# A change to a kernel

A Trainium2 kernel in Tile. Each change is traced through the code before it is run; then its result is given, and at the end why.

## The inputs

From the reference program:

~~~python
D_MODEL = 1024
BATCH = 1
SEQ = 1024
DEPTH = 2
CTX_LEN = 256
GRID_W = 64
ROPE_THETA = 10000.0
EPS = 1e-6
NEG_INF = -1e30
F32 = jnp.float32
ATTN_BLOCK = 128
MLA_HEADS = 4
MLA_Q_LORA = 256
MLA_KV_LORA = 256
MLA_NOPE = 128
MLA_ROPE = 64
MLA_V = 128
CMLP_GROUPS = 4
CMLP_GROUP_DIM = 128
CMLP_CHUNK = 128
CMLP_WIDTH = CMLP_GROUPS * CMLP_GROUP_DIM
RET_HEADS = 4
RET_QK = 64
RET_V = 128
RET_CHUNK = 128
RET_QK_W = RET_HEADS * RET_QK
RET_V_W = RET_HEADS * RET_V
SWA_Q_HEADS = 8
SWA_KV_HEADS = 2
SWA_HEAD_DIM = 64
SWA_WINDOW = 128
SWA_BLOCK = 128
SWA_Q_W = SWA_Q_HEADS * SWA_HEAD_DIM
SWA_KV_W = SWA_KV_HEADS * SWA_HEAD_DIM
FFN_HIDDEN = -(-8 * D_MODEL // (3 * 256)) * 256
AB_KV_WIDTH = MLA_KV_LORA + MLA_ROPE
AB_IN = AB_KV_WIDTH + MLA_Q_LORA + 2 * CMLP_WIDTH
AB_OUT = MLA_HEADS * MLA_V + CMLP_WIDTH
CD_KV_WIDTH = RET_QK_W + RET_V_W + 2 * SWA_KV_W
CD_IN = CD_KV_WIDTH + RET_QK_W + RET_V_W + SWA_Q_W
CD_OUT = RET_V_W + SWA_Q_W
N_EVEN = (DEPTH + 1) // 2
def setup_inputs(seed: int = 0) -> dict:
    key = jax.random.key(seed)
    ks = iter(jax.random.split(key, 32))
    D = D_MODEL
    def nrm(shape, s):
        return jax.random.normal(next(ks), shape, F32) * s
    decay_logit = jnp.asarray(np.log(2.0 ** (5 + np.arange(RET_HEADS)) - 1.0), dtype=F32)
    return dict(
        x=nrm((BATCH, SEQ, D), 1.0),
        c=nrm((BATCH, D), 1.0),
        ctx=nrm((BATCH, CTX_LEN, D), 1.0),
        c_ctx=nrm((D,), 1.0),
        ada_w=nrm((DEPTH, D, 6 * D), 0.5 * D ** -0.5),
        ada_b=nrm((DEPTH, 6 * D), 0.02),
        norm_mix=1.0 + nrm((DEPTH, D), 0.02),
        norm_ffn=1.0 + nrm((DEPTH, D), 0.02),
        norm_final=1.0 + nrm((D,), 0.02),
        ffn_in=nrm((DEPTH, D, 2 * FFN_HIDDEN), D ** -0.5),
        ffn_out=nrm((DEPTH, FFN_HIDDEN, D), FFN_HIDDEN ** -0.5),
        ab_in=nrm((N_EVEN, D, AB_IN), D ** -0.5),
        ab_out=nrm((N_EVEN, AB_OUT, D), AB_OUT ** -0.5),
        mla_q_norm=1.0 + nrm((N_EVEN, MLA_Q_LORA), 0.02),
        mla_kv_norm=1.0 + nrm((N_EVEN, MLA_KV_LORA), 0.02),
        mla_wq_b=nrm((N_EVEN, MLA_Q_LORA, MLA_HEADS * (MLA_NOPE + MLA_ROPE)), MLA_Q_LORA ** -0.5),
        mla_wkv_b=nrm((N_EVEN, MLA_KV_LORA, MLA_HEADS * (MLA_NOPE + MLA_V)), MLA_KV_LORA ** -0.5),
        cmlp_v_norm=1.0 + nrm((N_EVEN, CMLP_WIDTH), 0.02),
        cmlp_ws=nrm((N_EVEN, CMLP_GROUPS, CMLP_CHUNK, CMLP_CHUNK), CMLP_CHUNK ** -0.5),
        cmlp_bs=1.0 + nrm((N_EVEN, CMLP_GROUPS, CMLP_CHUNK), 0.02),
        cd_in=nrm((N_ODD, D, CD_IN), D ** -0.5),
        cd_out=nrm((N_ODD, CD_OUT, D), CD_OUT ** -0.5),
        ret_decay_fwd=decay_logit + nrm((N_ODD, RET_HEADS), 0.05),
        ret_decay_bwd=decay_logit + nrm((N_ODD, RET_HEADS), 0.05),
        ret_norm=1.0 + nrm((N_ODD, RET_V_W), 0.02),
        swa_sink=nrm((N_ODD, SWA_Q_HEADS), 0.5),
    )
def setup_inputs(seed=0):
    import zlib
    import numpy as np
    out = dict(_drawn_inputs(seed))
    spreads = {}
    factors = {'norm_mix': 7.396,
     'norm_ffn': 6.637,
     'norm_final': 3.012,
     'mla_q_norm': 8.0,
     'mla_kv_norm': 8.0,
     'mla_wq_b': 3.489,
     'cmlp_v_norm': 8.0,
     'cmlp_bs': 8.0,
     'ret_norm': 8.0,
     'swa_sink': 8.0}
    for name, (base, spread) in spreads.items():
        noise = np.random.default_rng([zlib.crc32(name.encode()), seed]).standard_normal(out[name].shape)
        drawn = base * np.exp(spread * noise) if base else spread * noise
        out[name] = jnp.asarray(drawn.astype(out[name].dtype))
    for name, factor in factors.items():
        out[name] = (out[name] * factor).astype(out[name].dtype)
    return out
~~~

## The kernel

This version passes the check below. Parts that the changes do not touch are left out, as marked.

~~~python
import math
from contextlib import ExitStack
import numpy as np
import concourse.bass as bass
import concourse.tile as tile
from concourse import mybir
from concourse.masks import make_identity
F32 = mybir.dt.float32
F32R = mybir.dt.float32r
BF16 = mybir.dt.bfloat16
AF = mybir.ActivationFunctionType
ALU = mybir.AluOpType
AX = mybir.AxisListType
PSUM = bass.MemoryType.PSUM
DRAM = bass.MemoryType.DRAM
P = 128
D = 1024
KB = D // P
SEQ = 1024
CTX = 256
HID = 2816
NJ = HID // P
EPS = 1e-6
NEG = -1e30
CH = [(0, 512), (512, 512), (1024, 256)]
MLA_SCALE = (128 + 64) ** -0.5
SWAP = [(i + 16) % 32 for i in range(32)]
SHIFT_M, SCALE_M, GATE_M, SHIFT_F, SCALE_F, GATE_F = range(6)
def f32(ap):
    return ap.bitcast(F32)
def dit(ctx, tc, A, out):
    nc = tc.nc
    es = ExitStack
    sy, ac, ve, po = nc.sync, nc.scalar, nc.vector, nc.gpsimd
    te = nc.tensor
    def pool(stack, name, bufs=1, space=None, side=None):
        kw = dict(name=name, bufs=bufs, reuse_waits="tile")
        if side is not None:
            kw["side"] = side
        if space is not None:
            kw["space"] = space
        if space == DRAM:
            kw.pop("reuse_waits")
        return stack.enter_context(tc.tile_pool(**kw))
    uid = [0]
    def T(p, shape, tag, dt=F32, bufs=None):
        uid[0] += 1
        kw = {} if bufs is None else dict(bufs=bufs)
        return p.tile(list(shape), dt, tag=tag, name=f"{tag}_{uid[0]}", **kw)
    cst = pool(ctx, "cst")
    t2p = [None]
    dram = pool(ctx, "dram", space=DRAM)
    act = pool(ctx, "act")
    sAda = es()
    pada = pool(sAda, "pada", side="right")
# ... lines 56 to 80 left out
    def split(hi, lo, src, heng="act", leng="dve"):
        if heng == "act":
            ac.activation(hi, src, AF.Identity)
        else:
            ve.tensor_copy(hi, src)
        if leng == "dve":
            ve.tensor_tensor(lo, src, f32(hi), op=ALU.subtract)
        else:
            po.tensor_tensor(lo, src, f32(hi), op=ALU.subtract)
# ... lines 90 to 99 left out
        if (l, typ) not in mods:
# ... lines 101 to 107 left out
    def ada_scale(l, typ, s, b0, b1):
        if typ in (SCALE_M, SCALE_F):
            g = col("nmix" if typ == SCALE_M else "nffn", 16)[:, l * KB + b0 : l * KB + b1]
            ve.scalar_tensor_tensor(s, s, 1.0, g.unsqueeze(2).to_broadcast(list(s.shape)), op0=ALU.add, op1=ALU.mult)
    def ada_block(l, typ, b, whichs):
        blk = typ * KB + b
        if (l, typ) not in parts:
            parts[l, typ] = T(cst, [P, KB, 2, 2], f"pt_{l}{typ}")
        for h in range(2):
            w = T(pada, [P, 512], "adaw", bufs=2)
            with tc.issue_after(mark[0]):
# ... lines 119 to 129 left out
        ve.tensor_tensor(s, s, ada_cols(l, typ, 0, KB).to_broadcast([P, KB, n]), op=ALU.add)
        ada_scale(l, typ, s, 0, KB)
    ada_pending = []
    mark = [None]
    def ada_bg(n):
        for _ in range(min(n, len(ada_pending))):
            ada_pending.pop(0)()
    def ada_queue(l, typ, whichs):
        for b in range(KB):
            ada_pending.append(lambda b=b: ada_block(l, typ, b, whichs))
        ada_pending.append(lambda: ada_finish(l, typ, len(whichs)))
    class Rms:
# ... lines 142 to 150 left out
        def add(self, src):
            n = self.n
            self.count += 1
            if self.ps is not None:
                sq = t2k()
                self.last = ac.activation(sq[:, :n], src, AF.Square).ins
                te.matmul(self.ps, ones, sq[:, :n], start=self.count == 1, stop=self.count == self.total)
                return
            if self.acc is None:
                self.acc = t2k("acc")
                self.last = ac.activation(self.acc[:, :n], src, AF.Square).ins
                return
            sq = t2k()
            self.last = ac.activation(sq[:, :n], src, AF.Square).ins
            if self.count > self.early:
                self.late.append(sq)
# ... lines 167 to 174 left out
                for i, t in enumerate(terms):
                    te.matmul(ps, ones, t[:, :n], start=i == 0, stop=i == len(terms) - 1)
            self.summed = True
        def finish(self, in_order=False):
            n = self.n
            if not self.summed:
                self.sums()
            ps = self.ps
            r0, t = t2k()[:, :n], t2k()[:, :n]
            with es() if in_order else tc.issue_after(self.last):
                pl = ac.preload_act_table_set("natural_log_exp_and_others").ins
            with es() if in_order else tc.issue_after(pl):
                ac.activation(r0, ps, AF.Ln, bias=self.e)
            ac.activation(r0, r0, AF.Exp, scale=-0.5)
            ac.activation(t, r0, AF.Square)
            ve.scalar_tensor_tensor(t, ps, self.e, t, op0=ALU.add, op1=ALU.mult)
            self.r = t2k("rstd")
            ve.scalar_tensor_tensor(self.r[:, :n], t, -3.0, r0, op0=ALU.add, op1=ALU.mult)
        def apply(self, src, a, b, hi, lo):
            n = self.n
            t = t2k()
            ve.scalar_tensor_tensor(t[:, :n], src, a, self.r[:, :n], op0=ALU.mult, op1=ALU.mult)
            if b is None:
                b = 0.0
                ac.activation(hi, t[:, :n], AF.Identity)
            else:
                ac.activation(hi, t[:, :n], AF.Identity, bias=b)
            ve.scalar_tensor_tensor(lo, t[:, :n], b, f32(hi), op0=ALU.add, op1=ALU.subtract)
    def act_tile(c, shape, dt=F32R):
        return T(act, shape, "a16" if CH[c][1] == 512 else "a8", dt, 4 if CH[c][1] == 512 else 2)
    def act_pair(c):
        n = CH[c][1]
        return act_tile(c, [P, 8, n]), act_tile(c, [P, 8, n])
    wpools = []
    wnext = [0]
# ... lines 210 to 223 stand in the diff
            mark[0] = dma_after(after, raw, src)
        hi = T(wp, [P, 1024], "wh", F32R, bufs=bufs)
        lo = T(wp, [P, 1024], "wl", F32R, bufs=bufs)
        split(hi, lo, raw, "act", leng)
        return hi, lo
    def mmk(ps, w, xp, n, order):
        for i, k in enumerate(order):
            ks = slice(k * P, k * P + P)
            mm3(ps[:, :n], w[0][:, ks], w[1][:, ks], xp[0][:, k], xp[1][:, k], i == 0, i == KB - 1)
    deferred = []
    def run_deferred():
        if deferred:
            deferred.pop(0)()
    LATE = [4, 5, 6, 7, 0, 1, 2, 3]
    def mm_blk(w, c, xn, pop=True, order=range(KB)):
        while c not in xn:
            run_deferred()
        ps = T(pp, [P, 512], "ps")
        mmk(ps, w, xn[c], CH[c][1], order)
        if pop:
            run_deferred()
        return ps[:, : CH[c][1]]
    ocd = [T(dram, [P, 8, n], f"oc{c}") for c, (_, n) in enumerate(CH)]
    psA = es()
    pp = pool(psA, "psA", bufs=8, space=PSUM)
    sA = es()
    bc_c = pool(sA, "pcc")
    cond["c"] = T(bc_c, [P, D], "cond_c")
    sB = es()
    t2_pool(sB, "t2a")
    pB = pool(sB, "pB")
    sX = es()
    px = pool(sX, "px0")
    xs = [T(px, [P, 8, n], f"xA{c}") for c, (o, n) in enumerate(CH)]
    def load_cond(key, name):
        sy.dma_start(cond[key], A[name])
        ac.activation(cond[key], cond[key], AF.Silu)
    def load_x(c):
        for h in range(4):
            src = A["ctxT"] if c == 2 else A["xT"][c]
            sy.dma_start(xs[c][:, 2 * h : 2 * h + 2], src[:, 2 * h : 2 * h + 2])
    def load_kslice(src, p_, bufs):
        raw = t2k()
        mark[0] = sy.dma_start(raw, src).ins
        w = T(p_, [P, 2, 512], "wk", F32R, bufs)
# ... lines 269 to 271 left out
    rm = [Rms(n, 1024, KB, KB) for _, n in CH]
    wu = []
    for typ in (SCALE_M, SHIFT_M):
        mod_tile(0, typ)
    MIX = (SCALE_M, SHIFT_M)
    stage = [act_tile(1, [P, 4, 1024], F32) for _ in range(2)]
    stage += [T(px, [P, 4, 1024], "stage")]
    stage += [act_tile(2, [P, 2, 1024], F32) for _ in range(2)]
    slots = [(t, i) for t in stage for i in range(t.shape[1])]
# ... lines 281 to 286 left out
        ve.tensor_tensor_reduce(jk, ada_slot(typ, b), cond[which], op0=ALU.mult, op1=ALU.add, scale=1.0, scalar=0.0,
                                accum_out=mods[0, typ][:, b, i : i + 1])
    def ada_done(typ, which, b0, b1):
        i = WI[which]
        m_ = mods[0, typ][:, b0:b1, i : i + 1]
        ve.tensor_tensor(m_, m_, ada_cols(0, typ, b0, b1), op=ALU.add)
        ada_scale(0, typ, m_, b0, b1)
# ... lines 294 to 298 left out
    def ada_start(q):
# ... lines 300 to 302 left out
        for typ in MIX:
            ada_done(typ, "x", 2 * q, 2 * q + 2)
        for b in (2 * q, 2 * q + 1):
            wu.append(load_kslice(A["w_u"][b], pB, 8))
# ... lines 307 to 361 left out
    for typ in MIX:
# ... lines 363 to 366 left out
    sX.close()
    for typ in (GATE_M, SCALE_F, SHIFT_F, GATE_F):
        ada_queue(0, typ, ["x", "c"])
    for typ in (SCALE_M, SHIFT_M):
        ada_queue(1, typ, ["x", "c"])
# ... lines 372 to 378 left out
    u = [T(pBv, [P, 4, n], f"u{c}") for c, (_, n) in enumerate(CH)]
# ... lines 380 to 391 left out
    wl8 = [[T(pB, [P, 1024], "wk", F32R, 8) for _ in range(2)] for _ in range(2)]
# ... lines 393 to 395 left out
    def v_mm(gi):
        c, tbs = G[gi]
        sst[gi] = T(pBv, [P, 4, 4], "ss", bufs=2)
# ... lines 399 to 409 left out
    def v_post(gi):
# ... lines 411 to 428 left out
        sy.dma_start(ocd[c][:, 4:8], u[c])
# ... lines 430 to 437 left out
    ada_bg(6)
    v_mm(0)
    ada_bg(6)
    v_mm(1)
    ada_bg(6)
# ... lines 443 to 450 left out
    sB.close()
    sD = es()
    pD = pool(sD, "pD")
    sC = es()
    t2_pool(sC, "t2c", acc=2, rstd=1)
    pwC = pool(sC, "pwC")
    wpools[:] = [(pwC, 4, 1)]
# ... lines 458 to 469 left out
    pC = pool(sC, "pC")
    lraw = [T(pC, [P, 2, 512], f"lraw{i}") for i in range(2)]
    kvn = [T(pC, [P, 2, 1280], f"kvn{i}", F32R) for i in range(2)]
    wl_ = {}
    lst = {}
    def lat_mm(lat, c):
        if c == 0 and lat:
            wl_[lat] = [load_w(A["w_lat"][lat * 2 + i]) for i in range(2 if lat < 2 else 1)]
        n = CH[c][1]
        if lat == 2:
            lst[lat, c] = mm_blk(wl_[2][0], c, xn)
            deferred.append(lambda: lat_post(lat, c))
            return
        raw = lraw[lat]
# ... lines 484 to 489 left out
        deferred.append(lambda: lat_post(lat, c))
# ... lines 491 to 499 left out
        raw, r = lst[lat, c]
# ... lines 501 to 509 left out
    for i, st in enumerate(steps):
        lat_mm(*st)
        if i == 3:
            with tc.issue_after(mark[0]):
                sy.dma_start(rC, A["ropeC"])
                sy.dma_start(rS, A["ropeS"])
        ada_bg(1)
    wkv = [load_w(A["w_kv"][k]) for k in range(2)]
    run_deferred()
    Kt, Vt = [], []
    for c, (o, n) in enumerate(CH):
        kk = act_tile(c, [P, 8, n])
        vv = act_tile(c, [P, n // 64, 512])
        Kt.append(kk)
        Vt.append(vv)
# ... lines 525 to 536 left out
    sC.close()
    psA.close()
    sE = es()
    psD = es()
    pps = pool(psD, "psS", bufs=2, space=PSUM)
    pp = pool(psD, "psD", bufs=2, space=PSUM)
# ... lines 543 to 584 left out
    def score(qc, h, s):
# ... lines 586 to 600 left out
        st = T(pE, [P, 4], "st", bufs=4)
        ve.tensor_reduce(st[:, 0:1], S[:, :w], axis=AX.X, op=ALU.max)
        ve.tensor_scalar(st[:, 1:2], st[:, 0:1], -MLA_SCALE, None, op0=ALU.mult)
        pt = T(pE, [P, 1280], "P", bufs=2)
# ... lines 605 to 608 left out
    def transp(qc, h, s):
        u_ = U[qc, h]
        nk = 2 if qc == 4 else 10
        if u_["pt"] is None:
            u_["pt"] = []
            for k0 in range(0, nk, 4):
                m = min(4, nk - k0)
                u_["pt"].append(T(pE, [P, m, 2, 256], "pt8" if m == 4 else "pt4", F32R, 3 if m == 4 else 2))
# ... lines 617 to 624 left out
    def pv(qc, h):
# ... lines 626 to 633 left out
        if h == 0:
            ocs[qc] = T(pE, [P, 4, 256], "oc", bufs=1)
        ac.activation(ocs[qc][:, h], ps[:, :256], AF.Identity)
        if h == 3:
            c, o = (2, 0) if qc == 4 else (qc // 2, (qc % 2) * 256)
            mark[0] = sy.dma_start(ocd[c][:, 0:4, o : o + 256], ocs[qc]).ins
        del U[qc, h]
    def load_act(c, srcd, order=range(8)):
        n = CH[c][1]
        hi, lo = act_pair(c)
        for b in order:
            raw = t2k()
            sy.dma_start(raw[:, :n], srcd[c][:, b])
            split(hi[:, b], lo[:, b], raw[:, :n])
        return hi, lo
    acts, wpre = {}, {}
    def prefetch_out():
        acts[0] = load_act(0, ocd, LATE)
# ... lines 652 to 660 left out
    for i, un in enumerate(units):
# ... lines 662 to 670 left out
        ada_bg(2 if i < 6 else 0)
# ... lines 672 to 675 left out
    psD.close()
    sE.close()
    sD.close()
    sA.close()
    def cut(hi, lo, src, bias=None):
        b = 0.0 if bias is None else bias
        ac.activation(hi, src, AF.Identity, bias=b)
        if bias is None:
            ve.tensor_tensor(lo, src, f32(hi), op=ALU.subtract)
        else:
            ve.scalar_tensor_tensor(lo, src, b, f32(hi), op0=ALU.add, op1=ALU.subtract)
# ... lines 687 to 689 left out
    class Halves:
        def __init__(self, p_, *tags, bufs=None):
            self.h = [T(p_, [P, 4, 512], t, F32, (bufs or PXB)[t]) for t in tags]
# ... lines 693 to 699 left out
    def halves(pX):
        return Halves(pX, "w1", "rx"), Halves(pX, "w1", "wo")
    NP = NJ // 2
    NB = -(-NP // 2)
    HI = {n: i for i, n in enumerate(("B11", "B21", "T2", "T3", "T1", "T4", "B22"))}
    SI = {n: i for i, n in enumerate(("S2", "S4", "S3", "S1"))}
    PROD = [("A11", "B11", 0, True, 0, 0), ("A12", "B21", 1, True, 0, 0), ("S2", "T2", 0, False, 0, 4), ("S3", "T3", 1, True, 1, 4),
            ("S1", "T1", 0, False, 1, 4), ("A22", "T4", 1, False, 0, 4), ("S4", "B22", 0, False, 1, 0)]
    STEPS = [(i, b) for i in range(7) for b in range(NB)]
    class Seven:
        def __init__(self, l, xs_, pX, pT, lead):
            self.l, self.x, self.t, self.pX, self.pT, self.lead = l, xs_, {}, pX, pT, lead
            sh = mods[l, SHIFT_F]
# ... lines 713 to 716 left out
            self.xr = [T(dram, [P, 8, 512], f"xr{l}{c}") for c in range(2)]
            self.hd = [T(dram, [P, 7, 2, 512], f"hd{l}{b}") for b in range(NB)]
            self.sd = [T(dram, [P, 4, 2, 512], f"sd{l}{b}") for b in range(NB)]
            self.W1, self.raws, self.pre, self.hid, self.wor, self.ready = {}, {}, {}, {}, {}, {}
            self.nraw, self.t2 = 0, {}
        def spill(self, c, m):
            sy.dma_start(self.xr[c][:, m], self.x[c][:, m])
        def t8(self, shape, dt=F32R):
            return T(self.pT, shape, "tx", dt, 4)
        def alloc(self, name):
# ... lines 727 to 731 left out
            return self.t8([P, 4, 512]), self.t8([P, 4, 512])
        def scaled(self, c, r, k):
            y = self.x[c][:, k]
            ve.scalar_tensor_tensor(y, y, mod(self.l, "x", SCALE_F, k), r.r, op0=ALU.mult, op1=ALU.mult)
        def parts(self, name, at, raws, bias=None):
# ... lines 737 to 774 left out
        def second(self, r, at, which=("T2", "T3", "T1", "T4", "B22"), early=False):
# ... lines 776 to 784 left out
        def raw8(self, shape):
            i = self.nraw % 3
            self.nraw += 1
            return T(self.pX, shape, "rx", F32, 1) if i == 2 else T(self.pA, shape, "raw", F32, 2)
# ... lines 789 to 793 left out
        def load_into(self, raw, j):
            for h in range(2):
                sy.dma_start(raw[:, 2 * h : 2 * h + 2].rearrange("p a n -> p (a n)"), A["w_fi"][self.l, j, h])
            return raw
        def load_fi(self, j):
            if j < NJ:
                self.raws[j] = self.load_into(self.raw8([P, 4, 512]), j)
        def pre_w(self, j, raw, w):
            sy.dma_start(raw, A["w_fi"][self.l, j, 0])
            cut(w[:, 0], w[:, 1], raw.rearrange("p (a n) -> p a n", a=2))
            self.W1[j] = w[:, 0], w[:, 1]
        def split_1(self, j):
            if self.lead <= j < NJ:
                w = T(self.pX, [P, 2, 2, 512], "w1", F32R, 2)
                cut(w[:, 0], w[:, 1], self.raws[j][:, 0:2])
# ... lines 809 to 813 left out
        def front_2(self, j):
            Y = T(pp, [P, 512], "ps")
            self.mm4(Y, self.W1.pop(j), 1, "B21", True, True)
            self.pre[j].append(Y)
        def front_s(self, j):
            s1 = t2k("g0")
            ac.activation(s1, self.pre[j][0], AF.Identity)
            self.pre[j].append(s1)
# ... lines 822 to 826 left out
        def hid_sums(self, p):
            (b11, b12), (b21, b22) = self.hid.pop(2 * p), self.hid.pop(2 * p + 1)
# ... lines 829 to 837 left out
        def wo_load(self, p):
            raw = self.wor[p] = T(self.pX, [P, 4, 512], "wo", F32, 1)
# ... lines 840 to 845 left out
        def wo_store(self, p):
            sy.dma_start(self.sd[p // 2][:, :, p % 2], self.wor.pop(p))
        def main(self, bl):
            outs_ = []
            bk = None
            for j in range(NJ):
                f = j + 2 if self.lead <= j + 2 < NJ else None
# ... lines 853 to 857 left out
                kb = j - NJ + 2
# ... lines 859 to 862 left out
                nx = Back(self, j + 1, self.raws.pop(j + 1)) if j + 1 < NJ else None
                if j:
                    bl = Block(self, j, bk)
# ... lines 866 to 877 left out
                if nx:
                    nx.part(4)
# ... lines 880 to 894 left out
                if nx:
                    nx.part(3)
# ... lines 897 to 906 left out
                if j % 2:
                    self.wo_store(j // 2)
                    outs_.append(self.hid_sums(j // 2))
                bk = nx
# ... lines 911 to 913 left out
        def load_b(self, k):
# ... lines 915 to 925 left out
            mark[0] = sy.dma_start(raw[:, 1, :n], self.hd[b][:, HI[h], :n]).ins
            return raw
        def split_b(self, k, raw):
# ... lines 929 to 932 left out
            else:
                hi, lo = self.t8([P, 2, 2, 512]), self.t8([P, 2, 2, 512])
            cut(hi[:, :, :n], lo[:, :, :n], raw[:, :, :n])
            self.ready[k] = hi, lo
        def out(self, x, last_cuts, added, ended, bg=None):
            bank = {}
            for k, (i, b) in enumerate(STEPS):
                a, h, bk, start, c, m0 = PROD[i]
# ... lines 941 to 944 left out
                if start and b == 0:
                    bank[bk] = [T(pp, [P, 512], "ps") for _ in range(4)]
                hi, lo = self.ready.pop(k)
                n = min(2, NP - 2 * b)
                lastb = b == NB - 1
                for s in last_cuts if lastb and i == 6 else [slice(0, 512)]:
                    for q, mi in [(q, mi) for mi in range(4) for q in range(n)] if lastb else [(q, mi) for q in range(n) for mi in range(4)]:
                        ms = slice(mi * P, mi * P + P)
                        ps = bank[bk][mi]
                        mm3(ps[:, s], hi[:, 0, q, ms], lo[:, 0, q, ms], hi[:, 1, q, s], lo[:, 1, q, s],
                            start and b == 0 and q == 0, lastb and q == n - 1, not start)
                        if lastb and q == n - 1:
                            m = m0 + mi
                            y = x[c][:, m, s]
                            ve.scalar_tensor_tensor(y, ps[:, s], mod(self.l, "x", GATE_F, m), y, op0=ALU.mult, op1=ALU.add)
# ... lines 960 to 962 left out
    class Back:
# ... lines 964 to 969 left out
        def part2(self):
            w = T(self.sv.pA2, [P, 2, 1, 512], "w2", F32R, 2)
            cut(w[:, 0], w[:, 1], self.raw[:, 3:4])
            self.w2 = w[:, 0], w[:, 1]
        def part(self, n):
            w = T(self.sv.pA2, [P, 2, 2, 512], "w34", F32R, 3)
            a = 0 if n == 3 else 2
            cut(w[:, 0], w[:, 1], self.raw[:, a : a + 2])
            setattr(self, f"w{n}", (w[:, 0], w[:, 1]))
    class Block:
        def __init__(self, sv, j, w):
            self.sv, self.j, self.w = sv, j, w
            self.X, self.g0 = sv.pre.pop(j)
# ... lines 983 to 988 left out
            self.Z = T(pp, [P, 512], "ps")
            self.sv.mm4(self.Z, self.w.w4, 0, "T3", True, True)
        def z7(self):
            self.h1 = t2k()
            ac.activation(self.h1, self.Z, AF.Identity)
        def m5(self):
            self.sv.mm4(self.X, self.w.w4, 1, "T1", False, True)
        def c22(self):
            ve.tensor_tensor(self.h1, self.X, self.h1, op=ALU.add)
        def m4(self):
            self.sv.mm4(self.Z, self.w.w2, 0, "T4", False, True)
        def c21(self):
            ve.tensor_tensor(self.h0, self.Z, self.h0, op=ALU.add)
        def gate0(self):
            ve.tensor_tensor(self.h0, self.h0, self.g0, op=ALU.mult)
        def m3(self):
            self.sv.mm4(self.X, self.w.w3, 1, "B22", False, True)
        def gate1(self):
            g1 = t2k("g0")
            ac.activation(g1, self.X, AF.Silu)
            ve.tensor_tensor(self.h1, self.h1, g1, op=ALU.mult)
            self.sv.hid[self.j] = self.h0, self.h1
    def seven_pools(stack, l):
        p_ = t2p[0] = pool(stack, f"pA{l}")
        t2n.update(t2k=7, g0=6)
        t2a.update(rstd="g0", acc="g0")
        return p_
    sAda.close()
    psE = es()
    pp = pool(psE, "psE", bufs=8, space=PSUM)
    sX = es()
    pX = pool(sX, "pX0", side="right")
    sA = es()
    pA = seven_pools(sA, 0)
    sC = es()
# ... lines 1024 to 1032 stand in the diff
        srcx = A["ctxT"] if c == 2 else A["xT"][c]
        for h in range(2):
            sy.dma_start(x[c][:, 4 * h : 4 * h + 4], srcx[:, 4 * h : 4 * h + 4])
    def which(c):
        return "c" if c == 2 else "x"
    class MixerOut:
        def __init__(self, l, wsrc, leng="pool"):
            self.l, self.wsrc, self.leng = l, wsrc, leng
            self.rm, self.xn, self.w = {}, {}, {}
        def load(self, m):
            self.w[m] = load_w(self.wsrc(m), self.leng)
        def block(self, m, c, acts):
            if c not in self.rm:
                self.rm[c] = Rms(CH[c][1], 1024)
            if m not in self.w:
                self.load(m)
            ps = mm_blk(self.w[m], c, acts, order=LATE)
            xm = x[c][:, m]
            ve.scalar_tensor_tensor(xm, ps, mod(self.l, which(c), GATE_M, m), xm, op0=ALU.mult, op1=ALU.add)
            self.rm[c].add(xm)
        def norm(self, c):
            norm_apply(self.xn, self.rm[c], x[c], c, self.l, SCALE_F, SHIFT_F)
        def sweep(self, cs, acts):
            for m in range(8):
                for c in cs:
                    self.block(m, c, acts)
            self.w = {}
    def norm_apply(xn, r, xc, c, l, sc, sh):
        def later():
            r.finish()
            pair = act_pair(c)
            for b in range(KB):
                r.apply(xc[:, b], mod(l, which(c), sc, b), mod(l, which(c), sh, b), pair[0][:, b], pair[1][:, b])
            xn[c] = pair
# ... lines 1067 to 1128 stand in the diff
    sL = es()
    pC = pool(sL, "pC0")
    sv.pA = pA
    couts = [T(pp, [P, 512], "ps") for _ in range(4)]
    def ctx_load(j, what):
        if what == "fi":
            t = act_tile(0, [P, 2, 2, 1024])
            dst = [((t[:, 0, i], t[:, 1, i]), A["w_fi"][0, j, i]) for i in range(2)]
# ... lines 1137 to 1143 stand in the diff
            for k in range(KB):
                ks = slice(k * P, k * P + P)
                mm3(ps[:, i * CTX : i * CTX + CTX], hi[:, ks], lo[:, ks], xn[2][0][:, k], xn[2][1][:, k], k == 0, k == KB - 1)
        g = t2k()
        ac.activation(g[:, :CTX], ps[:, :CTX], AF.Silu)
        ve.tensor_tensor(g[:, :CTX], g[:, :CTX], ps[:, CTX:], op=ALU.mult)
        h = T(pC, [P, 2, CTX], "ch", F32R, 2)
        cut(h[:, 0], h[:, 1], g[:, :CTX])
        chid[j] = h
    def ctx_out(j):
        hi, lo = cw.pop(("fo", j))[0]
        h = chid.pop(j)
        for m in range(KB):
            ms = slice(m * P, m * P + P)
            ps = couts[m // 2][:, m % 2 * CTX : m % 2 * CTX + CTX]
            mm3(ps, hi[:, ms], lo[:, ms], h[:, 0], h[:, 1], j == 0 and m % 2 == 0, j == NJ - 1, True)
# ... lines 1160 to 1168 stand in the diff
        if j + 2 < NJ:
            ctx_load(j + 2, "fi")
        if j:
            ctx_out(j - 1)
        if j == 1:
            mo.rm[1].finish()
        if 2 <= j < 6:
            sv.t1_raw(mo.rm[1], j - 2)
# ... lines 1177 to 1183 stand in the diff
                sv.load_fi(1)
        if j == NJ - 4:
            sv.pre_w(0, T(pC, [P, 1024], "cr", F32, 3), sv.t8([P, 2, 2, 512]))
        if j >= NJ - 2:
            k = j - NJ + 3
            sv.pre_w(k, T(pC, [P, 1024], "cr", F32, 3), sv.t8([P, 2, 2, 512]))
    sv.second(None, None, ("T2",), True)
    ctx_out(NJ - 1)
    ada_bg(1000)
    sL.close()
    sC.close()
    sM = es()
    sM.enter_context(tc.manual_schedule())
    for j in range(3):
        sv.front_1(j)
        sv.front_2(j)
    sW = es()
    pW = sv.pA2 = pool(sW, "pW0")
    bk = Back(sv, 0, sv.raws.pop(0))
    sv.second(None, None, ("T3",), True)
    bk.part2()
    for i in range(4):
        bk.comb(i)
    d = T(pW, [P, 8, CTX], "w34", F32, 3)
    for m in range(KB):
        ac.activation(d[:, m], couts[m // 2][:, m % 2 * CTX : m % 2 * CTX + CTX], AF.Identity, scale=mod(0, "c", GATE_F, m))
# ... lines 1210 to 1220 stand in the diff
    sv.front_3(1)
    sv.front_s(2)
    bl.u1()
    def at0(name, k):
        if (name, k) == ("T4", 0):
            bl.m5()
        if (name, k) == ("T4", 2):
            sv.front_3(2)
            bl.z7()
        if (name, k) == ("B22", 0):
            bl.m4()
        if (name, k) == ("B22", 1):
            bl.c22()
    sv.second(None, at0, ("T4", "B22"), True)
    sv.load_fi(3)
    sv.main(bl)
    sM.close()
    sW.close()
    sB0 = es()
    pxB = pool(sB0, "pxB")
    x = [T(pxB, [P, 8, 512], f"xb{c}") for c in range(2)]
    for c in range(2):
        sy.dma_start(x[c], sv.xr[c])
    xd = [T(dram, [P, 8, 512], f"xd{c}") for c in range(2)]
    rm1, xn1 = {}, {}
    rm1[0] = Rms(512, 1024, KB, 2)
    rm1[1] = Rms(512, 1024, KB, 3)
    for c in range(2):
        rm1[c].eng = ve
    zd = {nm: T(dram, [P, k, 1280], f"z{nm}") for nm, k in (("rk", 2), ("rq", 2), ("rg", 4), ("rv", 4))}
    cdw = [("sk", 0), ("sv", 0), ("rk", 0), ("rk", 1), ("sq", 0), ("sq", 1), ("sq", 2), ("sq", 3), ("rq", 0), ("rq", 1)]
    cdw += [("rv", 0), ("rv", 1), ("rv", 2), ("rv", 3), ("rg", 0), ("rg", 1), ("rg", 2), ("rg", 3)]
    pend = []
    def sk_split(raw, o, n):
        for kv, (a, b) in enumerate(((slice(0, 64), slice(64, P)), (slice(64, P), slice(0, 64)))):
            hi, lo = (kst[kv][t][:, o : o + n] for t in range(2))
            ac.activation(hi[a], raw[a], AF.Identity)
            ac.activation(hi[b], raw[a], AF.Identity)
            ve.tensor_tensor(lo[a], raw[a], f32(hi[a]), op=ALU.subtract)
            ve.tensor_tensor(lo[b], raw[a], f32(hi[a]), op=ALU.subtract)
    def sv_tr(raw, o, n):
        ps = T(pp, [P, 512], "ps")
        nt = n // P
        for t in range(nt):
            te.transpose(ps[:, t * P : t * P + P], raw[:, t * P : t * P + P], ident)
        pv_ = ps[:, :n].rearrange("p (t k d) -> p t k d", t=nt, k=2)
        d = svt[:, o // P : o // P + nt]
        split(d[:, :, :, 0], d[:, :, :, 1], pv_)
    def cd_epi(kind, m):
        def epi(_, c, ps):
            o, n = CH[c]
            if kind == "sq":
                raw = sqT[:, m, o : o + n]
            else:
                raw = t2k()[:, :n]
            ac.activation(raw, ps, AF.Identity)
            while pend:
                pend.pop()()
            if kind not in ("sv", "rv", "rg") and c < 2:
                rope(raw, o, n)
            if kind in ("rk", "rq", "rv", "rg"):
                (ac if kind == "rg" else sy).dma_start(zd[kind][:, m, o : o + n], raw)
            elif kind == "sk":
                pend.append(lambda: sk_split(raw, o, n))
            elif kind == "sv":
                deferred.append(lambda: sv_tr(raw, o, n))
# ... lines 1287 to 1293 stand in the diff
        m_ = mod_tile(1, typ)
        ve.tensor_tensor_reduce(adc[:, 1], w, adc[:, 0], op0=ALU.mult, op1=ALU.add, scale=1.0, scalar=0.0,
                                accum_out=m_[:, b, 0:1])
        if b == KB - 1:
            m_ = m_[:, :, 0:1]
            ve.tensor_tensor(m_, m_, ada_cols(1, typ, 0, KB), op=ALU.add)
            ada_scale(1, typ, m_, 0, KB)
    wt = {}
    def pre_cd(wi):
        raw = T(pX, [P, 1024], "wo", F32, 1)
        sy.dma_start(raw, A["w_cd"][wi])
        w = T(pX, [P, 2, 1024], "w1", F32R, 2)
        cut(w[:, 0], w[:, 1], raw)
        wt[wi] = w[:, 0], w[:, 1]
    def bg0(i, b):
        if (i, b) == (1, 0):
            t = [T(pX, [P, 8, CTX], "w1", F32, 2) for _ in range(2)]
            sy.dma_start(t[0], xc0)
            sy.dma_start(t[1], dc0)
            ve.tensor_tensor(t[0], t[0], t[1], op=ALU.add)
            r = rm1[2] = Rms(CTX, 1024)
            r.eng = ve
            for k in range(KB):
                r.add(t[0][:, k])
            x.append(t[0])
# ... lines 1319 to 1329 stand in the diff
        if i in (1, 5):
            rm1[0].add(x[0][:, m])
        if i in (4, 6):
            rm1[1].add(x[1][:, m])
        if i in (5, 6) and m % 4 == 3:
            sy.dma_start(xd[c][:, m - 3 : m + 1], x[c][:, m - 3 : m + 1])
        if i in (1, 4) and m % 4 == 3:
            sy.dma_start(xd[c][:, m - 3 : m + 1], x[c][:, m - 3 : m + 1])
    def cd_blk(wi, c):
        epis[wi](0, c, mm_blk(wt[wi], c, xn1, False))
    def ended0(i, s):
        if i in (5, 6):
            c = i - 5
            if c:
                cd_blk(10, 2)
            norm_apply(xn1, rm1[c], x[c], c, 1, SCALE_M, SHIFT_M)
            run_deferred()
    sv.out(x, [slice(0, 512)], added0, ended0, bg0)
    xn = xn1
    for wi, c in ((10, 0), (11, 2), (11, 0)):
        cd_blk(wi, c)
    t2p[0] = pT
    t2n["tx"] = 4
    t2a["t2k"] = "tx"
    for wi in (10, 11):
        cd_blk(wi, 1)
    sB0.close()
    sA.close()
    sT.close()
    sX.close()
    sL = es()
    pwA = pool(sL, "pwA")
    SC = 64 ** -0.5
    sG = es()
    pG = pool(sG, "pG")
# ... lines 1365 to 1367 left out
    sH = es()
    pwB = pool(sH, "pwB2")
# ... lines 1370 to 1373 left out
    wpools[:] = [(pwA, 2, 1), (pwB, 2, 1)]
    wnext[0] = 0
    wh_ = {wi: load_w(A["w_cd"][wi]) for wi in (12, 13, 0)}
    sy.dma_start(rC, A["ropeC"])
    rl = sy.dma_start(rS, A["ropeS"]).ins
    wh_[1] = load_w(A["w_cd"][1])
    rl = mark[0]
    for wi in (12, 13, 0, 1, 4, 5, 6, 7, 2, 3):
        w = wh_[wi] if wi in wh_ else load_w(A["w_cd"][wi], after=rl)
        for c in [0, 1, 2] if wi < 4 or wi > 11 else [0]:
            epis[wi](0, c, mm_blk(w, c, xn))
    sH.close()
    psE.close()
    wpools[:] = [(pwA, 2, 1)]
    psI = es()
    pps = pool(psI, "psSw", bufs=2, space=PSUM)
    pp = pool(psI, "psI", bufs=4, space=PSUM)
    sI = es()
# ... lines 1392 to 1424 left out
    def piece(wi, c, load):
        def go():
            if load:
                wcur[0] = load_w(A["w_cd"][wi])
# ... lines 1429 to 1434 left out
    pieces.append(piece(14, 0, True))
# ... lines 1436 to 1439 left out
    def swa_q(i):
# ... lines 1441 to 1443 left out
        for e, (a, b) in enumerate(((slice(0, 64), slice(64, P)), (slice(64, P), slice(0, 64)))):
            src = sqT[a, :, tk]
            ac.activation(qv[a, :, e], src, AF.Identity)
            ve.tensor_tensor(qv[b, :, e], src, f32(qv[a, :, e]), op=ALU.subtract)
# ... lines 1448 to 1451 left out
    def swa_score(i, hp):
# ... lines 1453 to 1456 left out
        sm = T(pI, [P, 2, 640], "sm", bufs=3)
        st = T(pI, [P, 6, 2], "sst", bufs=4)
# ... lines 1459 to 1478 left out
    def swa_tr(i, hp):
        lo, hi = blocks(i)
        nk = hi - lo + 3
        sm = U.pop((i, hp))
        pts = []
        for k0 in range(0, nk, 2):
# ... lines 1485 to 1491 left out
            pts.append(pt)
        V[i, hp] = pts
    def swa_pv(i, hp):
# ... lines 1495 to 1497 left out
        pts = V.pop((i, hp))
# ... lines 1499 to 1503 left out
        bt = T(pI, [P, 256], "bt", bufs=2)
        ac.activation(bt[64:P], acc[64:P, :256], AF.Identity)
        if hp == 0:
            osw[i] = T(pI, [P, 4, P], "osw", bufs=2)
        ve.tensor_tensor(osw[i][0:64, hp], acc[0:64, 0:P], bt[64:P, 0:P], op=ALU.add)
        ve.tensor_tensor(osw[i][64:P, hp], acc[0:64, P:256], bt[64:P, P:256], op=ALU.add)
        if hp == 3:
            (ac if i == 7 else sy).dma_start(ocd[i // 4][:, 4:8, (i % 4) * P : (i % 4) * P + P], osw.pop(i))
# ... lines 1512 to 1529 left out
    sI.close()
    psI.close()
    sG.close()
    psJ = es()
    pp = pool(psJ, "psJ", bufs=8, space=PSUM)
    sF = es()
    sX = es()
    pX = pool(sX, "pX", side="right")
    x = list(halves(pX))
    t2_pool(sF, "t2j", t2k=5)
    sJ = es()
# ... lines 1541 to 1543 left out
    rkc = T(pJ, [P, 2, CTX], "rkc")
# ... lines 1545 to 1558 left out
    def rg_piece(m):
        ac.activation(sg[:, m, :512], mm_blk(load_w(A["w_cd"][14 + m]), 0, xn), AF.Identity)
# ... lines 1561 to 1569 left out
    def st_a(tb):
        rv = T(pJ, [P, 4, P], "rvp", bufs=2)
        with tc.high_priority():
            last_rv[0] = sy.dma_start(rv, zd["rv"][:, :, tb * P : tb * P + P]).ins
        ps = T(pp, [P, 512], "ps")
        for m in range(2):
            src = rk[:, m, tb * P : tb * P + P] if tb < 8 else rkc[:, m, (tb - 8) * P : (tb - 7) * P]
            te.transpose(ps[:, m * P : m * P + P], src, ident)
        kd = T(pJ, [P, 4, 2, 64], "kd", bufs=4)
# ... lines 1579 to 1608 left out
    def st_b(tb):
# ... lines 1610 to 1614 left out
        if tb >= 8:
            Us[tb] = T(pJ, [P, 4, P], "us", bufs=2)
# ... lines 1617 to 1622 left out
    def scan(dst, prev, uu, half):
        for h in range(4):
            ve.scalar_tensor_tensor(dst[half, h], prev[half, h], cdc[half, h : h + 1], uu[half, h], op0=ALU.mult, op1=ALU.add)
    ats = {}
    dmv = dm.rearrange("p (a e) q -> p a e q", e=2)
    def att(c):
        tk = slice(c * P, c * P + P)
        at = T(pJ, [P, 512], "at", bufs=2)
        atv = at.rearrange("p (a e q) -> p a e q", a=2, e=2)
        pse = [T(pp, [P, 512], "ps") for _ in range(2)]
# ... lines 1633 to 1661 left out
    acts = {}
    def act_late(c):
        acts[c] = act_pair(c)
        for b in range(4, 8):
            raw = t2k()
            sy.dma_start(raw, ocd[c][:, b])
            split(acts[c][0][:, b], acts[c][1][:, b], raw, "act", "pool")
    act_late(0)
    mo = MixerOut(1, lambda m: A["w_cdo"][m], "dve")
    ys, rs = {}, {}
    def y_mm(c):
        tk = slice(c * P, c * P + P)
        qc_ = T(pJ, [P, 4, P], "qcat", bufs=2)
# ... lines 1675 to 1683 left out
        y = T(pJ, [P, 512], "kd", bufs=4)
# ... lines 1685 to 1689 left out
    def y_post(c):
# ... lines 1691 to 1698 left out
        hi, lo = acts[c // 4]
# ... lines 1700 to 1702 left out
    for i in range(8 + 3):
# ... lines 1704 to 1709 left out
        for _ in range(2 if i < 2 else 1):
            if scans:
                scans.pop(0)()
# ... lines 1713 to 1719 left out
        if i > 6:
            mo.block(m, 0, acts)
            m += 1
    for m in range(m, KB):
        mo.block(m, 0, acts)
    mo.w = {}
    sJ.close()
    sT = es()
    pT = pool(sT, "pT", side="right")
    pwB = pool(sF, "pwB3")
    wpools[:] = [(pwA, 2, 1), (pwB, 2, 2)]
    wnext[0] = 0
    mo.leng = "dve"
    mo.load(0)
    for h in range(4):
        sy.dma_start(x[1][:, 2 * h : 2 * h + 2], xd[1][:, 2 * h : 2 * h + 2])
    mo.load(1)
    LEAD = 5
    sv = Seven(1, x, pX, pT, LEAD)
    for m in range(KB):
        sv.spill(0, m)
    def first():
        mo.rm[0].finish()
        sv.first(mo.rm[0])
    deferred.append(first)
    mo.rm[1] = Rms(512, 1024, KB, 2)
    mo.rm[1].eng = ve
    for m in range(KB):
        mo.block(m, 1, acts)
        sv.spill(1, m)
        if m < LEAD:
            sv.pre_w(m, T(pwB, [P, 1024], "fr", F32, 2), sv.t8([P, 2, 2, 512]) if m else act_tile(2, [P, 2, 2, 512]))
        if m == 0:
            bk = Back(sv, 0, sv.load_into(act_tile(2, [P, 4, 512], F32), 0))
    sM = es()
    sM.enter_context(tc.manual_schedule())
    sv.front_1(0)
    mo.rm[1].sums()
    for j in range(LEAD):
        if j:
            sv.front_1(j)
        sv.front_2(j)
    sF.close()
    sL.close()
    sA = es()
    sv.pA = sv.pA2 = seven_pools(sA, 1)
    sv.load_fi(1)
    sv.load_fi(2)
    sv.front_s(0)
    bk.part2()
# ... lines 1770 to 1777 stand in the diff
            ("T2", 3): [lambda: sv.front_3(2), lambda: sv.front_s(3)], ("T3", 0): [lambda: sv.front_3(3), bl.m6],
            ("T3", 2): [lambda: sv.front_s(4)], ("T1", 0): [lambda: sv.front_3(4), bl.m7, bl.u1], ("T4", 0): [bl.m5],
            ("T4", 2): [bl.z7], ("B22", 0): [bl.m4], ("B22", 1): [bl.c22]}
    def at(name, k):
        for f_ in plan.get((name, k), ()):
            f_()
    sv.second(mo.rm[1], at)
    sv.load_fi(3)
    sv.main(bl)
    sM.close()
    rm1 = {0: Rms(512, 1024, KB, 3)}
    cuts = [slice(0, 256), slice(256, 512)]
    for c in range(2):
        x[c] = act_tile(0, [P, 8, 512], F32)
        sy.dma_start(x[c], sv.xr[c])
    def done1(c, s, r):
        n = r.n
        r.finish()
        for b in range(KB):
            y = x[c][:, b, s]
            ve.scalar_tensor_tensor(y, y, col("nfin", 8)[:, b : b + 1], r.r[:, :n], op0=ALU.mult, op1=ALU.mult)
            if b % 2:
                sy.dma_start(out[c, :, b - 1 : b + 1, s], x[c][:, b - 1 : b + 1, s])
    def added1(i, c, m, s):
        if i in (1, 5):
            rm1[0].add(x[0][:, m])
        if i == 4:
            for q_ in range(2):
                rm1[1, q_].add(x[1][:, m, cuts[q_]])
        if i == 6:
            rm1[1, s.start // 256].add(x[1][:, m, s])
    def ended1(i, s):
        if i == 3:
            for q_ in range(2):
                rm1[1, q_] = Rms(256, 1024, KB, 3)
# ... lines 1813 to 1817 left out
    sA.close()
    sT.close()
    sX.close()
    psJ.close()
COL_OFFSETS = {}
def layout(inp):
    f = lambda a: np.ascontiguousarray(np.asarray(a, dtype=np.float32))
    I = {k: np.asarray(v) for k, v in inp.items()}
# ... lines 1826 to 1835 left out
    R["ctxT"] = f(I["ctx"][0].reshape(CTX, KB, P).transpose(2, 1, 0))
# ... lines 1837 to 1840 left out
    def addcol(name, v):
        v = np.asarray(v).reshape(-1, P).T
        COL_OFFSETS[name] = sum(a.shape[1] for a in colv)
        colv.append(v)
# ... lines 1845 to 1867 left out
    R["w_fi"] = f(np.stack([blk(I["ffn_in"][l]).reshape(2, NJ, P, 1024).transpose(1, 0, 2, 3) for l in range(2)]))
    R["w_fo"] = f(I["ffn_out"].reshape(2, NJ, P, 1024))
# ... lines 1870 to 1897 left out
    fi = np.concatenate([np.arange(16), np.arange(16), np.arange(16, 32), np.arange(16, 32)])
    sg = np.where(np.arange(64) % 32 < 16, -1.0, 1.0).astype(np.float32)
    R["ropeC"] = f(np.tile(cs[:, fi].T, (2, 1)))
    R["ropeS"] = f(np.tile((sn[:, fi] * sg).T, (2, 1)))
    return R
def kernel(**inputs):
# ... lines 1904 to 1907 left out
    aps = {
        n: nc.dram_tensor(f"in_{n}_dram", a.shape, mybir.dt.from_np(a.dtype), kind="ExternalInput").ap()
        for n, a in arrays.items()
# ... lines 1911 to 1915 left out
    r = run_bass_kernel_spmd(nc, [{f"in_{n}_dram": a for n, a in arrays.items()}], core_ids=[0])
    y = np.asarray(r.results[0]["out_dram"])
    return np.ascontiguousarray(y.transpose(0, 3, 2, 1).reshape(1, SEQ, D))
~~~

## The check

Each version is built for the chip and then run in the instruction-level simulator with its race detector on. The run must end, and the outputs must be finite and agree with the reference within bounds. A version can fail by a data race, a semaphore race, a deadlock, NaN or inf, wrong values, a read of memory that it has not written, or a refusal by the build. The simulator fills memory that was never written with NaN and refuses most reads of bytes that still belong to an earlier tile. Tile gives a tile its slot at its first write; tiles of one tag take their slots in the order in which the code first writes them, while other ready work may be reordered; a deadlock over slots is found when the kernel is built.

## Change 1, to the kernel above

~~~diff
--- before.py
+++ after.py
@@ -210,14 +210,10 @@
     def dma_after(ins, dst, src):
         with tc.issue_after(ins):
             return sy.dma_start(dst, src).ins
-    halves_ = [None, 0]
-    def raw_half():
-        halves_[1] ^= 1
-        return halves_[0][:, halves_[1]]
     def load_w(src, leng="pool", after=None):
         wp, bufs, rb = wpools[wnext[0] % len(wpools)]
         wnext[0] += 1
-        raw = T(wp, [P, 1024], "raw", bufs=rb) if rb else raw_half()
+        raw = T(wp, [P, 1024], "raw", bufs=rb)
         if after is None:
             mark[0] = sy.dma_start(raw, src).ins
         else:
@@ -1024,9 +1020,10 @@
     pada = pool(sC, "pada0")
     cond["x"] = T(pada, [P, D], "cond_x0")
     cond["c"] = T(pada, [P, D], "cond_c0")
+    sT = es()
+    pT = pool(sT, "pT0", side="right")
     sL = es()
     pwA = pool(sL, "pwA0")
-    wpools[:] = [(pwA, 4, 2)]
     x = dict(enumerate(halves(pX)))
     x[2] = T(pA, [P, 8, CTX], "raw", F32, 2)
     def load_x_res(c):
@@ -1067,62 +1064,54 @@
         deferred.append(later)
     mo = MixerOut(0, lambda m: A["w_abo"][m])
     mo.w.update(wpre)
+    sv = Seven(0, x, pX, pT, 3)
+    xc0 = T(dram, [P, 8, CTX], "xc0")
+    dc0 = T(dram, [P, 8, CTX], "dc0")
+    cw, chid = {}, {}
+    def part8(t, src, raw):
+        mark[0] = sy.dma_start(raw, src).ins
+        cut(t[0], t[1], raw)
+        return t
+    def load8(src):
+        t = sv.t8([P, 2, 1024])
+        return part8((t[:, 0], t[:, 1]), src, T(pwA, [P, 1024], "raw", F32, 4))
+    def load_m(m):
+        mo.w[m] = load8(mo.wsrc(m % KB))
     for m in (2, 3):
-        mo.load(m)
+        load_m(m)
+    acts[2] = load_act(2, ocd, LATE)
     load_x_res(0)
-    acts[2] = load_act(2, ocd)
     for m in (4, 5):
-        mo.load(m)
+        load_m(m)
     load_x_res(2)
     for key, name in (("x", "c"), ("c", "c_ctx")):
         sy.dma_start(cond[key], A[name])
         ac.activation(cond[key], cond[key], AF.Silu)
-    sv = Seven(0, x, pX, None, 3)
-    xc0 = T(dram, [P, 8, CTX], "xc0")
-    dc0 = T(dram, [P, 8, CTX], "dc0")
     for m in range(KB):
-        mo.block(m, 0, acts)
-        if m + 2 < KB:
-            for m_ in (m + 2, m + 3):
-                if m_ < KB and m_ not in mo.w:
-                    mo.load(m_)
+        for c in (0, 2):
+            mo.block(m, c, acts)
+        sv.spill(0, m)
+        if m > 1:
+            load_m(m + 4)
+        if m == 3:
+            acts[1] = load_act(1, ocd, LATE)
         if m == 4:
-            acts[1] = load_act(1, ocd)
-    mo.w = {m: load_w(mo.wsrc(m), "dve") for m in range(2)}
-    load_x_res(1)
-    for m in range(KB):
-        sv.spill(0, m)
+            load_x_res(1)
+    sy.dma_start(xc0, x[2])
+    mo.w = {m - KB: w for m, w in mo.w.items() if m >= KB}
     def first0():
         mo.rm[0].finish()
         sv.first(mo.rm[0])
     deferred.append(first0)
-    for m in range(KB):
-        mo.block(m, 2, acts)
-        ada_bg(m % 2)
-    sL.close()
-    sT = es()
-    pT = sv.pT = pool(sT, "pT0", side="right")
-    sL = es()
-    pwB = pool(sL, "pwB0")
-    wpools[:] = [(pwB, 2, 0)]
-    halves_[0] = T(pA, [P, 2, 1024], "raw", F32, 2)
-    mo.w = {m: load_w(mo.wsrc(m), "dve") for m in range(2)}
-    sy.dma_start(xc0, x[2])
     mo.norm(2)
     mo.rm[1] = Rms(512, 1024, KB, 2)
-    cw, chid = {}, {}
-    def ctx_part(dst, src, raw):
-        mark[0] = sy.dma_start(raw, src).ins
-        cut(dst[0], dst[1], raw)
-        return dst
     for m in range(KB):
         mo.block(m, 1, acts)
         sv.spill(1, m)
-        ada_bg(1)
+        if m + 4 < KB:
+            mo.w[m + 4] = load8(mo.wsrc(m + 4))
         if m in (5, 6):
-            t = sv.t8([P, 2, 1024])
-            cw.setdefault(("fi", 0), []).append(
-                ctx_part((t[:, 0], t[:, 1]), A["w_fi"][0, 0, m - 5], raw_half()))
+            cw.setdefault(("fi", 0), []).append(load8(A["w_fi"][0, 0, m - 5]))
     mo.w = {}
     xn = mo.xn
     sL.close()
@@ -1137,7 +1126,7 @@
         else:
             t = sv.t8([P, 2, 1024])
             dst = [((t[:, 0], t[:, 1]), A["w_fo"][0, j])]
-        cw[what, j] = [ctx_part(d, src, T(pC, [P, 1024], "cr", F32, 3)) for d, src in dst]
+        cw[what, j] = [part8(d, src, T(pC, [P, 1024], "cr", F32, 3)) for d, src in dst]
     def ctx_in(j):
         ps = T(pp, [P, 512], "ps")
         for i, (hi, lo) in enumerate(cw.pop(("fi", j))):
@@ -1160,9 +1149,6 @@
     while 2 not in xn:
         run_deferred()
     ctx_load(1, "fi")
-    ada_bg(1000)
-    for typ in (GATE_M, SCALE_F, GATE_F):
-        ada_queue(1, typ, ["x"])
     for j in range(NJ):
         ctx_in(j)
         ctx_load(j, "fo")
@@ -1177,7 +1163,8 @@
             sv.t3_raw(j - 2)
         if 6 <= j < 10:
             sv.t24_raw(j - 6)
-        ada_bg(1 + (j % 4 == 1))
+        if j < NJ - 5:
+            ada_bg(1)
         if j == 10:
             with tc.issue_after(mark[0]):
                 sv.load_fi(0)
@@ -1210,11 +1197,11 @@
     sy.dma_start(dc0, d)
     sv.load_fi(2)
     sv.front_s(0)
+    bk.part(4)
     bk.part(3)
     sv.front_3(0)
     bl = Block(sv, 0, bk)
     sv.front_s(1)
-    bk.part(4)
     sv.second(None, None, ("T1",), True)
     bl.m6()
     bl.m7()
@@ -1287,7 +1274,7 @@
         return epi
     epis = [cd_epi(*w) for w in cdw]
     adc = T(pX, [P, 2, 1024], "wo", F32, 1)
-    ada_tail = [(SHIFT_F, b) for b in range(KB)]
+    ada_tail = [(typ, b) for typ in (GATE_M, SCALE_F, SHIFT_F, GATE_F) for b in range(KB)]
     def ada_one(typ, b):
         w = T(pX, [P, 2, 1024], "w1", F32, 2)[:, 0]
         sy.dma_start(w.rearrange("p (h n) -> p h n", h=2), A["ada"][1, typ * KB + b].rearrange("h p n -> p h n"))
@@ -1319,11 +1306,13 @@
         if (i, b) == (2, 1):
             norm_apply(xn1, rm1[2], x[2], 2, 1, SCALE_M, SHIFT_M)
             run_deferred()
-        if (i, b) == (2, 3):
+        if (i, b) == (2, 2):
             sy.dma_start(adc[:, 0], A["c"])
             ac.activation(adc[:, 0], adc[:, 0], AF.Silu)
-        if (i, b) > (2, 3) and b % 2 and ada_tail:
-            ada_one(*ada_tail.pop(0))
+        if (i, b) >= (2, 3):
+            for _ in range(1 + (b == NB - 1)):
+                if ada_tail:
+                    ada_one(*ada_tail.pop(0))
         if i == 6 and b in (1, 3):
             pre_cd(10 + b // 2)
     def added0(i, c, m, s):
@@ -1770,8 +1759,8 @@
     for i in range(4):
         bk.comb(i)
     mo.rm[1].finish(True)
+    bk.part(4)
     bk.part(3)
-    bk.part(4)
     sv.front_3(0)
     bl = Block(sv, 0, bk)
     plan = {("T2", 0): [lambda: sv.front_s(1)], ("T2", 1): [lambda: sv.front_3(1), lambda: sv.front_s(2)],
~~~

### Trace

1. The hunks, in the diff's order:
 - `raw_half` is removed, and `load_w` always takes tag "raw" with `rb` buffers.
 - `pT0` opens earlier, and the layer-0 `wpools` line goes.
 - The layer-0 mixer is rewritten. Weights come through `load8` (tag "tx" 4 slots, `pwA` "raw" 4 slots), chunks 0 and 2 are interleaved, and the `ada_bg` calls there are dropped.
 - `ctx_load` uses `part8`.
 - The mid-kernel `ada_bg(1000)` and the `ada_queue(1, ...)` for GATE_M, SCALE_F, GATE_F go.
 - The ctx loop calls `ada_bg(1)` for `j < NJ - 5`.
 - `bk.part(4)` moves before `bk.part(3)` in both layers (tag "w34", 3 slots).
 - `ada_tail` grows to four types.
 - `bg0` gets a new schedule, with `adc` (tag "wo", 1 slot) and the `ada_one` tiles (tag "w1", 2 slots).

2. Is any `load_w` left with `rb` 0? The removed `[(pwB, 2, 0)]` was the printed user. The other printed `wpools` settings give 1 or 2. Layer 0 now loads through `load_m`. This closes on the printed lines.

3. Do the "tx" slots turn over in the mixer? The order is w2, w3, w4, w5, then w6 after blocks (2,0) and (2,2), w7 after m=3, and keys 8 to 11 after m=4 to 7. Each takes the slot of a weight whose two blocks are already issued. `mo.w` then becomes keys 0 to 3. In the chunk-1 loop w4 to w7 load after blocks 0 to 3, and the two "fi" tiles at m=5, 6 reuse the slots of w4 and w5, already used. No block needs a later load, so the rotation advances.

4. Space: formerly `pwA` held wh 16 + wl 16 + raw 8 = 40 KiB, and later `pT` 32 + `pwB` 16 = 48 KiB, with `pA0` and `pada0` open. Now `pT` 32 + raw 16 = 48 KiB. The peak of the later phase is not exceeded by these pools. Where `wpre` lives is in left-out lines, so whether `acts[2]` shares a slot with it cannot be settled.

5. Are the modulations complete? Queued for layer 0: 4 × 9 = 36, then 2 × 9 = 18, total 54. Printed consumption is 18 before attention, 12 in attention and one per latent step. The rest is taken by `ada_bg(1)` for j = 0 to 14, before the `ada_bg(1000)` after the ctx loop. Layer-1 SCALE_M and SHIFT_M are therefore traced before `norm_apply(..., 1, ...)`. The other layer-1 types now depend on `ada_tail`.

6. `part(4)` before `part(3)`: both write a "w34" tile with 3 slots. `Block` reads `w3` in `T2` and later in `B22`, and `w4` in `T3` and then again in `T1`. With 3 slots, the order of these two adds no wait for a slot by itself. In `main` the printed calls already run `part(4)` before `part(3)`.

7. `ada_tail`: 4 types × 8 blocks = 32 entries. NP = 11 and NB = 6, so b runs 0 to 5. Taking `bg0` once per step (the call itself is left out), the pops are:
 - i=2: b=3, 4, 5 give 1 + 1 + 2 = 4.
 - i=3, 4, 5: 5 + 2 = 7 each, total 21, running total 25.
 - i=6: b=0 gives 26, b=1 gives 27, b=2 gives 28, b=3 gives 29, b=4 gives 30, b=5 gives 32.
 All 32 get traced, the last at (6, 5), so no column of GATE_F would be missing.

8. In the old schedule, `(i, b) > (2, 3) and b % 2` gave (2,5), three at i=3, three at i=4, and the eighth at (5,1). The last reader of `adc` stood before `if i == 6 and b in (1, 3): pre_cd(...)`. Does that still hold? At (6,1) 27 of 32 are gone. Five `ada_one` calls follow the first `pre_cd`.

9. What does `pre_cd(10)` at (6,1) need? `raw = T(pX, [P, 1024], "wo", F32, 1)`: the tag has one slot, and `adc = T(pX, [P, 2, 1024], "wo", F32, 1)` took it at (2,2) through `sy.dma_start(adc[:, 0], A["c"])`. The slot returns when all accessors of `adc` are done. Every `ada_one` reads `adc[:, 0]` and writes `adc[:, 1]`, so the release waits for the one at (6,5). The DMA into `raw` therefore waits for five instructions later in the code.

10. Can those five run ahead of `raw`? Each writes `w = T(pX, [P, 2, 1024], "w1", F32, 2)[:, 0]`. `pre_cd(10)` also takes a "w1" tile, written by `cut(w[:, 0], w[:, 1], raw)`, which comes before them in the code. First writes of one tag go in code order, so the `ada_one` at (6,2) takes its slot only after that `cut`. The `cut` reads `raw`, `raw` waits for `adc`, and `adc` waits for that same `ada_one`. This is a cycle.

11. Could two slots in "w1" loosen it? Even with the order of first writes set aside, `pre_cd(10)` and `pre_cd(11)` (at b=3) hold both slots, with `wt[10]` and `wt[11]` read until `cd_blk(wi, 1)` after `sv.out`. The calls at (6,4) and (6,5) come later and want a third tile. `raw` for 11 also shares the one "wo" slot. The cycle stays. The manual schedule `sM` is closed before `sv.out`, but no reordering of ready work opens a cycle of dependences.

12. Forecast: steps 9 and 10 give a slot cycle on every schedule, between `adc` in "wo" and the `pre_cd` tile in "w1", to be found when the kernel is built. The riskiest other place, `wpre` against `acts[2]`, is unseen and could only add another wait of the same sort. A deadlock is expected, before any value is computed.

Verdict before the run: it deadlocks (chance of passing: 5 in 100).

### Result

The version deadlocked.

~~~text
DeadlockException: Deadlock detected!
Tile wo_1894_12676 (needed by I-12677, InstDMACopy from kernel.py::1291) is waiting for a slot of tag 'wo' of pool 'pX0' (bufs=1); all of that tag's slots are held by wo_1710_11332.
Tile a8_2036_13889 (needed by I-13890, InstDMACopy from kernel.py::1411) is waiting for a slot of tag 'a8' of pool 'act' (bufs=2); all of that tag's slots are held by a8_1767_11772, a8_1768_11773.
If the tiles on a line above must be live at the same time, raise bufs= for their tag or give some of them another tag.
  line 1902, in kernel: with tile.TileContext(nc) as tc:
~~~

## Trying a fix

Steps 9 and 10 found it: wo_1894_12676, whose DMA at line 1291 is in `pre_cd`, waits for `adc`, wo_1710_11332, held by the five late `ada_one` calls. The 'a8' line likely follows from it. All 32 calls must precede (6, 1).

~~~diff
--- before.py
+++ after.py
@@ -1311,5 +1311,5 @@
             ac.activation(adc[:, 0], adc[:, 0], AF.Silu)
         if (i, b) >= (2, 3):
-            for _ in range(1 + (b == NB - 1)):
+            for _ in range(1 + b % 2):
                 if ada_tail:
                     ada_one(*ada_tail.pop(0))
~~~

The pops become 2 + 1 + 2 = 5 at i=2 and 9 at each of i=3, 4, 5: 32 in all, the last at (5, 5). The last use of `adc` then precedes every `pre_cd`, and no "w1" tile of `ada_one` follows one. No tile or byte is added. What remains is a fault hidden behind the deadlock, such as a race or wrong values, and the assumption that `bg0` runs once per step. Chance of passing: 85 in 100.

The patched version passed the check.

The run confirms that the slot cycle is gone; the patched version was not run on a chip. The patch cures the fault for the check and keeps all four types in `ada_tail`. It gives up the calls at i=6, drawing them forward to odd b. "All 32 calls must precede (6, 1)" is too strict: a pop at (6,1) itself still comes before `pre_cd(10)`, and a separate slot for `adc` would also break this cycle, though that was not tried and the room for it is not shown. Both counts assume one unprinted `bg0` call per step.

## Why change 1 failed

A tile's only slot returns after its last accessor, and first writes of one tag keep the order of the code. A work list that reads `adc` and writes "w1" tiles must therefore end before `pre_cd` asks for both tags. Before the change, the eight entries of `ada_tail` ran out at (5,1), so `adc` was free by then.

On a chip. The build stops while the instructions are being ordered, so no program exists and nothing reaches a chip.

The trace in hindsight. The forecast was right, and by the real cause. Steps 9 and 10 decided it. Step 11 is false, though nothing rests on it: with the order of first writes set aside, the "w1" tiles of `pre_cd` would hold no slot until their `cut`, which waits for `raw` and so for `adc`, and the remaining `ada_one` calls could run first and free `adc`. The cycle therefore needs the order that step 10 uses. The recounts of steps 7 and 8 agree with the code: 25 entries after i=5, 27 at (6,1), five left, and the eighth old pop at (5,1). Step 7 rested on the unprinted call of `bg0` once per step; the reported "wo" wait and the pass of the patched version agree with it. Step 4 left the slot of `wpre` open; the message names no such wait, and the patched version keeps those lines.

To carry over. When a work list drained inside a loop grows, count at which step its last entry runs and compare that with the next tile that needs a slot those entries keep held. Then check whether a shared second tag orders the remaining entries behind that tile.
